# A change to a kernel

A Trainium2 kernel in Tile for eight cores. Each change is traced through the code before it is run; then its result is given, and at the end why.

## The inputs

From the reference program:

~~~python
D_MODEL = 1024
BATCH = 1
SEQ = 512
DEPTH = 1
D_MIX = D_MODEL
D_HG = D_MIX // 2
HG_HEAD_DIM = 128
HG_HEADS = D_HG // HG_HEAD_DIM
D_RG = D_MIX - D_HG
RG_BLOCKS = 8
RG_BLOCK_DIM = D_RG // RG_BLOCKS
RG_CONV_W = 4
RG_CONV_LEFT = RG_CONV_W // 2
RG_C = 8.0
D_FF = 2816
CHUNK = 64
EPS = 1e-6
N_MOD = 9
IN_COLS = 5 * D_HG + 2 * D_RG
kernel_name = "hymba_hgrn2_rglru_macaron_adaln"
~~~

The reference program's inputs, by name, type and shape, before any split over the cores:

~~~text
x: bfloat16 [1, 512, 1024]
c: bfloat16 [1, 1024]
w_ada: bfloat16 [1, 1024, 9216]
b_ada: bfloat16 [1, 9216]
ffn1_norm: bfloat16 [1, 1024]
ffn1_w1: bfloat16 [1, 1024, 2816]
ffn1_w3: bfloat16 [1, 1024, 2816]
ffn1_w2: bfloat16 [1, 2816, 1024]
mix_norm: bfloat16 [1, 1024]
w_in: bfloat16 [1, 1024, 3584]
hg_lb_fwd: bfloat16 [2, 512]
hg_lb_bwd: bfloat16 [2, 512]
hg_out_norm: bfloat16 [1, 128]
rg_conv_w: bfloat16 [1, 4, 512]
rg_conv_b: bfloat16 [1, 512]
rg_wa_fwd: bfloat16 [1, 8, 64, 64]
rg_ba_fwd: bfloat16 [1, 512]
rg_wx_fwd: bfloat16 [1, 8, 64, 64]
rg_bx_fwd: bfloat16 [1, 512]
rg_lam_fwd: bfloat16 [1, 512]
rg_wa_bwd: bfloat16 [1, 8, 64, 64]
rg_ba_bwd: bfloat16 [1, 512]
rg_wx_bwd: bfloat16 [1, 8, 64, 64]
rg_bx_bwd: bfloat16 [1, 512]
rg_lam_bwd: bfloat16 [1, 512]
w_out: bfloat16 [1, 1024, 1024]
ffn2_norm: bfloat16 [1, 1024]
ffn2_w1: bfloat16 [1, 1024, 2816]
ffn2_w3: bfloat16 [1, 1024, 2816]
ffn2_w2: bfloat16 [1, 2816, 1024]
final_norm: bfloat16 [1024]
~~~

## The kernel

This version passes the check below. Parts that the changes do not touch are left out, as marked.

~~~python
import numpy as np
import ml_dtypes
from concourse import mybir
import concourse.bass as bass
F32 = mybir.dt.float32
BF = mybir.dt.bfloat16
U8 = mybir.dt.uint8
AF = mybir.ActivationFunctionType
OP = mybir.AluOpType
ET = mybir.EngineType
G8 = [list(range(8))]
EPS = 1e-6
W8 = ("core_a", "core_b", "hbm")
NPBF = ml_dtypes.bfloat16
LV = 7
LNEXP = "natural_log_exp_and_others"
EXPTH = "exp_and_others"
SILUSET = "silu_and_others"
def input_shard_spec():
    s = {
        "x": (None, W8, None), "c": (None, W8), "w_ada": (None, W8, None),
        "ffn1_w1": (None, None, W8), "ffn1_w3": (None, None, W8), "ffn1_w2": (None, W8, None),
# ... lines 23 to 32 left out
def _tables():
    i = np.arange(128)
    u, t = i[:, None], i[None, :]
    X = u ^ t
# ... lines 37 to 63 left out
def _static():
    i = np.arange(128)
    ident = (i[:, None] == i[None, :]).astype(np.float32)
    dup = ((i[:, None] % 64) == (i[None, :] % 64)).astype(np.float32)
    return np.concatenate([ident, dup, np.ones((128, 128), np.float32)], 1).astype(NPBF)
def kernel(tc, ins, outs):
    with tc.manual_schedule(engines={ET.Activation, ET.PE, ET.DVE, ET.SP, ET.Pool}):
        _body(tc, ins, outs)
def _body(tc, ins, outs):
    nc = tc.nc
    V, S, P, T, Q = nc.vector, nc.scalar, nc.gpsimd, nc.tensor, nc.sync
# ... lines 75 to 87 left out
    ):
        ring = [0]
        def psum(name="p", dt=F32, shape=(128, 512), pool=None):
            if pool is None:
                pool = (psp, pse, pss_, psp, pse, pss_, psp)[ring[0] % 7]
                ring[0] += 1
            return pool.tile(list(shape), dt, name=name, tag="p")
        def warm(n, rhs, pool=None):
            d = psum("pw", pool=pool) if pool else ps1.tile([128, 512], F32, name="po")
            for _ in range(n):
                T.matmul(d[:], lhsT=rhs[:, 0:128], rhs=rhs, start=True, stop=True)
        kp = lambda ap: ap.rearrange("(k p) c -> p k c", p=128)
        rows = lambda ap: ap.rearrange("(j p) -> j p", p=128)
        zer = sb.tile([128, 512], BF, name="zer")
        st1 = sb.tile([32, 128], BF, name="st1")
        st2 = sb.tile([128, 128], BF, name="st2")
# ... lines 104 to 106 left out
        stat = sb.tile([128, 384], BF, name="stat")
        ident, dup, ones = stat[:, 0:128], stat[:, 128:256], stat[:, 256:384]
        xo = sb.tile([64, 1024], BF, name="xo")
        stc = sb.tile([1, 128], BF, name="stc")
        S.dma_start(out=stat[:], in_=stat_d[:, :])
        Q.dma_start(out=xo[:], in_=ins["x"][0])
        wadaA = sb.tile([128, 2048], BF, name="wadaA", tag="wg")
        Q.dma_start(out=wadaA[:], in_=ins["w_ada"][0, :, 0:2048])
        w1, w3, w2 = [None, None], [None, None], [None, None]
        def load_ffn(n, gate=None):
            f = "ffn%d_" % (n + 1)
            w1[n] = sb.tile([128, 8, 352], BF, name=f + "w1", tag="w1")
            w3[n] = sb.tile([128, 8, 352], BF, name=f + "w3", tag="w3")
            w2[n] = sb.tile([128, 3, 1024], BF, name=f + "w2", tag="w2")
            if gate is not None:
                for w in (w1[n], w3[n], w2[n]):
                    V.tensor_copy(w[0:1, 0, 0:1], gate)
            r1, r3 = kp(ins[f + "w1"][0]), kp(ins[f + "w3"][0])
            for k in (slice(0, 2), slice(2, 4), slice(4, 8)) if n == 0 else (slice(0, 4), slice(4, 8)):
                if n == 0 and k.start == 4:
                    yield
                Q.dma_start(out=w1[n][:, k, :], in_=r1[:, k, :])
                Q.dma_start(out=w3[n][:, k, :], in_=r3[:, k, :])
            if n == 0:
                yield
            Q.dma_start(out=w2[n][:, 0:2, :], in_=kp(ins[f + "w2"][0, 0:256]))
            Q.dma_start(out=w2[n][0:96, 2, :], in_=ins[f + "w2"][0, 256:352])
        loads1 = load_ffn(0)
        next(loads1)
        pid = Q.partition_id()
        head = pid // 2
        dr = pid % 2
        mhalf = sb.tile([128, 1], F32, name="mhalf")
        epst = sb.tile([128, 2], F32, name="epst")
        P.memset(mhalf[:], -0.5)
        P.memset(epst[:, 0:1], EPS)
        P.memset(epst[:, 1:2], 1e-18)
        P.dma_start(out=stc[:], in_=ins["c"][0:1, :])
        P.dma_start(out=st1[16:24, :], in_=rows(ins["ffn1_norm"][0]))
        P.dma_start(out=st1[0:16, :], in_=rows(ins["b_ada"][0, 0:2048]))
        P.dma_start(out=st2[8:16, :], in_=rows(ins["mix_norm"][0]))
        P.dma_start(out=st2[16:24, :], in_=rows(ins["ffn2_norm"][0]))
        Q.dma_start(out=st2[64:120, :], in_=rows(ins["b_ada"][0, 2048:9216]))
        Q.dma_start(out=st2[33:35, :], in_=ins["hg_lb_fwd"][:, bass.ds(head * 128, 128)])
        Q.dma_start(out=st2[35:37, :], in_=ins["hg_lb_bwd"][:, bass.ds(head * 128, 128)])
        for a in (0, 64):
            Q.dma_start(out=st2[40:44, a:a + 64], in_=ins["rg_conv_w"][0])
            Q.dma_start(out=st2[44:45, a:a + 64], in_=ins["rg_conv_b"][0:1, :])
        def mods_mm(w, a, b, name, recv=True):
            n = b - a
            pm = psum("pm" + name)
            for j in range(n):
                T.matmul(pm[:, j:j + 1], lhsT=w[:, (a + j) * 128:(a + j + 1) * 128], rhs=cs[:], start=True, stop=True)
            mine = sb.tile([128, n], F32, name="mm" + name)
            V.tensor_copy(mine[:], pm[:, 0:n])
            return mine, sb.tile([128, 8, n], F32, name="me" + name) if recv else None
        def mods_sum(m, ev, bias):
            V.tensor_reduce(m, ev[:].rearrange("p r j -> p j r"), mybir.AxisListType.X, OP.add)
            V.tensor_tensor(m, m, bias, OP.add)
        ssq = sb.tile([64, 2], F32, name="ssq")
        mse = sb.tile([64, 1], F32, name="mse")
        rst = sb.tile([64, 1], F32, name="rst")
        dg = sb.tile([64, 64], BF, name="dg")
        xT = sb.tile([128, 8, 8, 64], BF, name="xT", tag="fe")
        xnT = sb.tile([128, 8, 64], BF, name="xnT")
        evA_ = sb.tile([128, 8, 16], F32, name="meA")
        with tc.collective(replica_groups=G8, shared_outs=[evA_[:], xT[:]], sems=5, stream="m") as cc:
            S.preload_act_table_set(SILUSET)
            warm(8, zer[:])
            scr = wk.tile([64, 1024], BF, name="scr", tag="za")
            S.activation(scr[:, 0:512], xo[:, 0:512], AF.Square, accum_out=ssq[:, 0:1])
            V.scalar_tensor_tensor(scr[:, 512:1024], xo[:, 512:1024], 1.0, xo[:, 512:1024], OP.mult, OP.mult, accum_out=ssq[:, 1:2])
            V.scalar_tensor_tensor(mse[:], ssq[:, 0:1], 1024.0 * EPS, ssq[:, 1:2], OP.add, OP.add)
            P.tensor_tensor(rst[:], mse[:], mhalf[0:64, 0:1], OP.pow)
            P.dma_start(out=st2[24:32, :], in_=rows(ins["final_norm"]))
# ... lines 182 to 184 left out
            cs = sb.tile([128, 1], BF, name="cs")
# ... lines 186 to 193 left out
            v1 = sb.tile([128, 24], F32, name="v1")
# ... lines 195 to 199 left out
            for i in range(4):
                d = xT[:, 2 * i:2 * i + 2]
                w_.append((cc.remote_dma_broadcast_einops(d, xnT[:, 2 * i:2 * i + 2, :], remote_sem=cc.sems[i],
                                                          repeat="R p d t -> S p d R t"), d))
            for s_, (inc, d) in zip([cc.sems[4]] + list(cc.sems[0:4]), w_):
                cc.wait_inc(s_, inc, acquire=[d])
        V.tensor_copy(v1[:], p1[:, 0:24])
        V.tensor_copy(w1[0][0:1, 4, 0:1], mineA[0:1, 0:1])
        V.tensor_copy(w3[0][0:1, 4, 0:1], mineA[0:1, 0:1])
        warm(6, zer[:])
        ga1 = sb.tile([128, 8], F32, name="ga1")
        evA = sb.tile([128, 16], F32, name="evA")
        mods_sum(evA[:], evA_, v1[:, 0:16])
        V.scalar_tensor_tensor(ga1[:], evA[:, 8:16], 1.0, v1[:, 16:24], OP.add, OP.mult)
        wa = sb.tile([128, 128], BF, name="wa")
        wx = sb.tile([128, 128], BF, name="wx")
        rxp = sb.tile([128, 516], BF, name="rxp")
        Vv = sb.tile([128, 4, 128], BF, name="Vv")
        V0 = sb.tile([128, 4, 128], BF, name="V0")
        V1 = sb.tile([128, 4, 128], BF, name="V1")
        f3 = sb.tile([128, 3, 512], BF, name="f3")
        Sin = sb.tile([128, 4, 128], BF, name="Sin")
# ... lines 222 to 224 left out
        next(loads1)
        wadaB = sb.tile([128, 7168], BF, name="wadaB", tag="wbig")
        Q.dma_start(out=wadaB[:, 0:3072], in_=ins["w_ada"][0, :, 2048:5120])
        for _ in loads1:
            pass
        for i, d in enumerate(("fwd", "bwd")):
            for j, nm in enumerate(("ba", "bx", "lam")):
                Q.dma_start(out=st2[37 + j:38 + j, 64 * i:64 * i + 64], in_=ins["rg_%s_%s" % (nm, d)][0:1, :])
        Q.dma_start(out=wadaB[:, 3072:7168], in_=ins["w_ada"][0, :, 5120:9216])
        win = sb.tile([128, 8, 512], BF, name="win")
        winr = kp(ins["w_in"][0])
        Q.dma_start(out=win[:, :, 128:256], in_=winr[:, :, bass.ds(dr * 512 + head * 128 + 512, 128)])
        Q.dma_start(out=win[:, :, bass.ds(dr * 64 + 384, 64)], in_=winr[:, :, bass.ds(pid * 64 + 3072, 64)])
        Q.dma_start(out=win[:, :, bass.ds(448 - dr * 64, 64)], in_=winr[:, :, bass.ds(pid * 64 + 2560, 64)])
        Q.dma_start(out=win[:, :, 0:128], in_=winr[:, :, bass.ds(head * 128, 128)])
        tabs = sb.tile([128, ntab], BF, name="tabs")
        Q.dma_start(out=tabs[:], in_=tabs_d.rearrange("d p c -> p d c")[:, bass.ds(dr, 1), :].rearrange("p d c -> p (d c)"))
        msk = sb.tile([128, 8, 64], U8, name="msk")
        Q.dma_start(out=msk[:].rearrange("p l t -> p (l t)"), in_=mask_d.rearrange("d p c -> p d c")[:, bass.ds(dr, 1), :].rearrange("p d c -> p (d c)"))
        for tl, nm in ((wa, "wa"), (wx, "wx")):
            Q.dma_start(out=tl[0:64, 0:64], in_=ins["rg_%s_fwd" % nm][0, 0])
            Q.dma_start(out=tl[64:128, 64:128], in_=ins["rg_%s_bwd" % nm][0, 0])
        Q.dma_start(out=win[:, :, 256:384], in_=winr[:, :, bass.ds(head * 128 + 1536, 128)])
        h1 = sb.tile([128, 8, 512], BF, name="h1", tag="hev")
# ... lines 249 to 256 left out
        MT = [(0, 128), (128, 128), (256, 96)]
        PC = [(0, 2), (2, 4), (4, 6), (6, 7), (7, 8)]
        def ffn_up(n, rhs, ksplit, mid=None, late=None, after=None):
            hid = sb.tile([128, 3, 512], BF, name="hid%d" % n, tag="hid")
            acc = [(psum("pa"), psum("pb")) for _ in MT]
            def mm(mi, which, k):
                m0, mw = MT[mi]
                w = (w1, w3)[which][n]
                T.matmul(acc[mi][which][0:mw, :], lhsT=w[:, k, m0:m0 + mw], rhs=rhs(k), start=(k == 0), stop=(k == 7))
# ... lines 266 to 271 left out
            for mi, (m0, mw) in enumerate(MT):
# ... lines 273 to 276 left out
                sl = wk.tile([128, 512], BF, name="sl")
# ... lines 278 to 280 left out
                else:
                    rsb, bias = late
                    za = wk.tile([128, 512], F32, name="za", tag="za")
                    V.tensor_tensor(za[0:mw], pa[0:mw, :], rsb[0:mw], OP.mult)
                    S.activation(sl[0:mw], za[0:mw], AF.Silu, bias=bias[0:mw, mi:mi + 1])
                    zb = wk.tile([128, 512], BF, name="zb")
# ... lines 287 to 291 left out
        def residual(xold, sums, gate, ga, name, send, lag=2, filler=None, defer=None):
            xnew = sb.tile([128, 8, 64], F32, name="x" + name, tag="xres" + name[-1])
            xg = sb.tile([128, 8, 64], BF, name="xg" + name, tag="xg")
            sq = wk.tile([128, 8, 64], BF, name="sq")
            rr = sb.tile([128, 1, 64], BF, name="rr" + name)
            pss = ps1.tile([128, 64], F32, name="po")
            def ss(a, b):
                for d in range(a, b):
                    T.matmul(pss[:], lhsT=ones, rhs=sq[:, d, :], start=(d == 0), stop=(d == 7))
# ... lines 301 to 314 left out
            def end():
# ... lines 316 to 319 left out
                ms = wk.tile([128, 64], F32, name="ms")
# ... lines 321 to 323 left out
                if filler:
                    sg_ = sb.tile([1, 1, 64], BF, name="sg_")
# ... lines 326 to 333 left out
        class Gather:
            def __init__(self, name, pieces, tag):
                self.ev = sb.tile([128, 8, 8, 64], BF, name="hev" + name, tag=tag)
                self.er = sb.tile([128, 1, 8, 64], BF, name="her" + name)
                self.eg = sb.tile([1, 1, 8, 64], BF, name="heg" + name)
                self.pieces, self.incs = pieces, []
                self.outs = [self.ev[:], self.er[:], self.eg[:]]
                self.n = len(pieces) + 2
            def start(self, cc, sems):
                self.cc, self.sems = cc, sems
            def send(self, t, a, b):
                dst = self.er[:] if a is None else self.eg[:] if a == "rms" else self.ev[:, a:b]
                src = t[:] if b is None else t[:, a:b, :]
                inc = self.cc.remote_dma_broadcast_einops(dst, src, remote_sem=self.sems[len(self.incs)],
                                                          repeat="R p d t -> S p d R t")
                self.incs.append((inc, dst))
            @property
            def hv(self):
                return self.ev[:].rearrange("p d r t -> p d (r t)")
            def finish(self, part=slice(None)):
                for s_, (inc, dst) in list(zip(self.sems, self.incs))[part]:
                    self.cc.wait_inc(s_, inc, acquire=[dst])
                f = lambda ap: ap.rearrange("p d r t -> p d (r t)")
                return f(self.ev[:]), f(self.er[:])
        def ffn_out(n, hid, xold, gate, ga, name, before, filler, gat):
            before()
            rcv = [sb.tile([128, 8, b - a, 64], BF, name="yrcv%d" % a, tag="yrcv%d" % a) for a, b in PC]
            snd = [sb.tile([128, b - a, 512], BF, name="ysnd%d" % a, tag="ysnd%d" % a) for a, b in PC]
            evc = filler[4]
            with tc.collective(replica_groups=G8, shared_outs=[r[:] for r in rcv] + gat.outs + [evc[:]], sems=len(PC) + gat.n + 1, stream="y") as cc:
                incs = []
                pys = {}
                gat.start(cc, cc.sems[len(PC):])
                def mm(dt, k):
                    if dt not in pys:
                        pys[dt] = psum("py")
                    mw = MT[k][1]
                    T.matmul(pys[dt][:], lhsT=w2[n][0:mw, k, dt * 128:(dt + 1) * 128], rhs=hid[0:mw, k, :],
                             start=(k == 0), stop=(k == 2))
                for dt in range(3):
                    mm(dt, 0)
                    mm(dt, 1)
                for q, (a, b) in enumerate(PC):
                    for dt in range(a, b):
                        for k in range(2 if dt < 3 else 0, 3):
                            mm(dt, k)
                        py, to, sc_ = pys[dt], snd[q][:, dt - a, :], gate[:, dt:dt + 1]
                        if dt in (2, 4, 6, 7):
                            S.activation(to, py[:], AF.Copy, scale=sc_)
                        else:
                            V.tensor_scalar(to, py[:], sc_, None, OP.mult)
                    incs.append(cc.remote_dma_broadcast_einops(rcv[q][:], snd[q][:], remote_sem=cc.sems[q],
                                                               rearrange="R p d (S t) -> S p R d t"))
                for q in range(len(PC)):
                    cc.wait_inc(cc.sems[q], incs[q], acquire=[rcv[q][:]])
                mine, ev = filler[3](), evc
                inc = cc.remote_dma_broadcast_einops(ev[:], mine[:], remote_sem=cc.sems[len(PC) + gat.n], repeat="R p f -> S p R f")
                cc.wait_inc(cc.sems[len(PC) + gat.n], inc, acquire=[ev[:]])
                def sums():
                    for q, (a, b) in enumerate(PC):
                        pr = psum("pr", F32, (128, (b - a) * 64), pool=pss_)
                        if q >= 2:
                            filler[0](q - 2)
                        for r in range(8):
                            T.matmul(pr[:], lhsT=ident, rhs=rcv[q][:, r].rearrange("p d t -> p (d t)"), start=(r == 0), stop=(r == 7))
                        yield a, b, pr
                xnew, xg, rr = residual(xold, sums(), None, ga, name, gat.send, filler=filler)
                return (xnew, xg, rr) + gat.finish(slice(1, None))
        def ffn_final(n, hid, xold, gate, ga):
            snd = [sb.tile([128, 8, 4, 32], BF, name="zsnd%d" % i, tag="ysnd%d" % (2 * i) if i < 3 else "zsnd3") for i in range(4)]
            rcv = [sb.tile([128, 8, 4, 32], BF, name="zrcv%d" % i, tag="yrcv%d" % (2 * i) if i < 3 else "zrcv3") for i in range(4)]
            fin = [sb.tile([128, 256], BF, name="fin%d" % s_) for s_ in range(2)]
            fe2 = sb.tile([128, 2, 8, 256], BF, name="fe2", tag="fe")
            fe = [fe2[:, s_] for s_ in range(2)]
            fr = [sb.tile([128, 8, 1], F32, name="fr%d" % s_) for s_ in range(2)]
            rs = [sb.tile([128, 1], F32, name="rsf%d" % s_) for s_ in range(2)]
            xn = sb.tile([128, 4, 4, 32], F32, name="xn", tag="xn")
            xf = [sb.tile([128, 2, 32, 4], BF, name="xf%d" % s_) for s_ in range(2)]
            sq = [sb.tile([128, 2, 4, 32, 4], BF, name="sqf%d" % s_) for s_ in range(2)]
# ... lines 413 to 415 left out
            with tc.collective(replica_groups=G8, shared_outs=[t[:] for t in rcv + fr] + fe, sems=10, stream="y") as cc:
                sems, incs = list(cc.sems), []
                pys = {}
                def mm(s_, dt, k):
                    if (s_, dt) not in pys:
                        pys[s_, dt] = psum("py", F32, (128, 256))
                    mw = MT[k][1]
                    T.matmul(pys[s_, dt][:], lhsT=w2[n][0:mw, k, dt * 128:(dt + 1) * 128], rhs=hv_[k][0:mw, s_],
                             start=(k == 0), stop=(k == 2))
                def bcast(dst, src, pat, **kw):
                    i = len(incs)
                    incs.append((cc.remote_dma_broadcast_einops(dst, src, remote_sem=sems[i], **{pat[0]: pat[1]}), dst))
# ... lines 428 to 442 left out
                for i in range(4):
                    cc.wait_inc(sems[i], incs[i][0], acquire=[rcv[i][:]])
                def total(i):
                    s_, c = i // 2, i % 2
                    pr = psum("pr", F32, (128, 128), pool=pss_)
                    for r in range(8):
                        T.matmul(pr[:], lhsT=ident, rhs=rcv[i][:, r].rearrange("p q t -> p (q t)"), start=(r == 0), stop=(r == 7))
                    x_ = xn[:, i]
                    V.tensor_tensor(x_, pr[:].rearrange("p (q t) -> p q t", t=32), xo_[:, c, s_], OP.add)
                    V.tensor_tensor(xf[s_][:, c].rearrange("p t q -> p q t"), x_, gao[:, c].unsqueeze(2).broadcast_to([128, 4, 32]), OP.mult)
                    S.activation(sq[s_][:, c], x_.unsqueeze(3).broadcast_to([128, 4, 32, 4]), AF.Square)
                def spread(i):
                    s_, cs_ = i // 2, slice(i % 2 * 128, i % 2 * 128 + 128)
                    pt = psum("pfin", BF, (128, 128), pool=psp)
                    T.transpose(pt[:], xf[s_][:, i % 2].rearrange("p t q -> p (t q)"), ident)
                    V.tensor_copy(fin[s_][:, cs_], pt[:])
                    bcast(fe[s_][:, :, cs_], fin[s_][:, cs_], ("repeat", "R p f -> S p R f"))
                def norm(s_):
                    ps_ = psum("pq_", F32, (128, 1), pool=pse)
                    for c in range(2):
                        for q in range(4):
                            T.matmul(ps_[:], lhsT=sq[s_][:, c, q].rearrange("p t e -> p (t e)"), rhs=ones[:, 0:1],
                                     start=(c == 0 and q == 0), stop=(c == 1 and q == 3))
                    ms = wk.tile([128, 1], F32, name="ms1")
                    S.activation(ms[:], ps_[:], AF.Ln, scale=1.0 / 1024, bias=epst[:, 0:1])
                    S.activation(rs[s_][:], ms[:], AF.Exp, scale=-0.5)
                    bcast(fr[s_][:], rs[s_][:], ("repeat", "R p f -> S p R f"))
                ov = out[0].rearrange("(r s t) (q f) -> s (t q) r f", s=2, t=32, q=4)
                def store(s_):
                    for i in range(4 + 3 * s_, 7 + 3 * s_):
                        cc.wait_inc(sems[i], incs[i][0], acquire=[incs[i][1]])
                    for r0, r1 in ((0, 2), (2, 8)):
                        for r in range(r0, r1):
                            if r < 5:
                                V.tensor_scalar(fe[s_][:, r, :], fe[s_][:, r, :], fr[s_][:, r, :], None, OP.mult)
                            else:
                                S.activation(fe[s_][:, r, :], fe[s_][:, r, :], AF.Copy, scale=fr[s_][:, r, :])
                        Q.dma_start(out=ov[s_][:, r0:r1, :], in_=fe[s_][:, r0:r1, :])
# ... lines 481 to 492 left out
        v2 = sb.tile([128, 120], F32, name="v2")
        xcur = sb.tile([128, 8, 64], F32, name="x0T", tag="xres0")
        hb = sb.tile([128, 2], F32, name="hb")
        gnh = sb.tile([128, 1], F32, name="gnh")
        lbd = sb.tile([128, 2], F32, name="lbd")
        cdiag = sb.tile([128, 4, 128], BF, name="cdiag")
        tb = lambda i, n=1: tabs[:, i * 128:(i + n) * 128]
        def mid():
            pxo = psum("pxo", BF, (128, 512))
            for k in range(8):
                T.transpose(pxo[:, k * 64:(k + 1) * 64], xo[:, k * 128:(k + 1) * 128], ident[0:64, 0:64])
            V.tensor_copy(xcur[:].rearrange("p d t -> p (d t)"), pxo[:])
            p2 = psum("pst2", BF, (128, 128))
            T.transpose(p2[:], st2[:], ident)
            V.tensor_copy(v2[:], p2[:, 0:120])
            V.tensor_scalar(hb[:], v2[:, 37:39], 0.5, None, OP.mult)
            V.tensor_scalar(gnh[:], v2[:, 32:33], 0.5, None, OP.mult)
            V.tensor_tensor(lbd[:], v2[:, 33:36:2], v2[:, 34:37:2], OP.subtract)
        mb1 = []
        def mid0():
            mine, ev = mods_mm(wadaB, 0, 24, "b")
            with tc.collective(replica_groups=G8, shared_outs=[ev[:]], sems=1, stream="mb") as cc:
                inc = cc.remote_dma_broadcast_einops(ev[:], mine[:], remote_sem=cc.sems[0], repeat="R p f -> S p R f")
                cc.wait_inc(cc.sems[0], inc, acquire=[ev[:]])
            mb1.append(ev)
        hid = ffn_up(0, lambda k: h1[:, k, :], 4, (mid0, mid))
        nlam = sb.tile([128, 1], F32, name="nlam")
        S.activation(nlam[:], v2[:, 39:40], AF.Softplus, scale=-1.0)
        S.preload_act_table_set(LNEXP)
        lbe_ = sb.tile([128, 2], F32, name="lbe_")
        S.activation(lbe_[:], lbd[:], AF.Exp)
        lbs = sb.tile([128, 2], F32, name="lbs")
        lb = sb.tile([128, 1], F32, name="lb")
        c2 = sb.tile([128, 2], F32, name="c2")
        nc4 = sb.tile([128, 1], F32, name="nc4")
        hsn = sb.tile([128, 2], F32, name="hsn")
        gm = sb.tile([128, 4, 8], F32, name="gm")
        rxm = sb.tile([128, 1], F32, name="rxm")
        cwm = sb.tile([128, 4], F32, name="cwm")
        evB = sb.tile([128, 56], F32, name="evB")
        def before_sums():
            mods_sum(evB[:, 0:24], mb1[0], v2[:, 64:88])
            V.tensor_scalar(gm[:, 3, :], evB[:, 0:8], 0.5, None, OP.mult)
            V.scalar_tensor_tensor(gm[:, 0, :], evB[:, 16:24], 1.0, v2[:, 8:16], OP.add, OP.mult)
            V.tensor_copy(sh23[:, 0, :], evB[:, 8:16])
        def params():
            V.tensor_scalar(lbe_[:], lbe_[:], 1.0, None, OP.add)
            V.reciprocal(lbs[:], lbe_[:])
            V.tensor_copy(lb[:], lbs[:, bass.ds(vdr, 1)])
            V.tensor_scalar(c2[:, 0:1], lb[:], -0.5, 0.5, OP.mult, OP.add)
            V.tensor_scalar(c2[:, 1:2], lb[:], -0.25, 0.25, OP.mult, OP.add)
            V.tensor_scalar(nc4[:], lb[:], 0.25, -0.25, OP.mult, OP.add)
            V.tensor_copy(rxm[:], tabs[:, 1408:1409])
            V.tensor_scalar(cwm[:], v2[:, 40:44], rxm[:], None, OP.mult)
            for j in range(4):
                V.tensor_scalar(cdiag[:, j, :], dup, cwm[:, j:j + 1], None, OP.mult)
        mb2 = [sb.tile([128, 8, 32], F32, name="mec")]
        def extra():
            return mods_mm(wadaB, 24, 56, "c", False)[0]
        def params2():
            mods_sum(evB[:, 24:56], mb2[0], v2[:, 88:120])
            V.tensor_scalar(hsn[:, 0:1], nlam[:, 0:1], -4.0, None, OP.mult)
            V.tensor_scalar(hsn[:, 1:2], nlam[:, 0:1], 4.0, None, OP.mult)
            V.scalar_tensor_tensor(gm[:, 1, :], evB[:, 40:48], 1.0, v2[:, 16:24], OP.add, OP.mult)
            V.tensor_scalar(gm[:, 2, :], evB[:, 48:56], 0.5, None, OP.mult)
            V.tensor_copy(sh23[:, 1, :], evB[:, 32:40])
        sh23 = sb.tile([128, 2, 8], BF, name="sh23")
        brow = sb.tile([1, 128], BF, name="brow")
        fb = sb.tile([128, 3], F32, name="fb")
        pfb = [None]
        PJ = [("pf", 128), ("prg", 384), ("pq", 0)]
        def shift_mm(i):
            if pfb[0] is None:
                pfb[0] = psum("pfb", F32, (128, 3), pool=pse)
            c0 = PJ[i][1]
            for k in range(8):
                T.matmul(pfb[0][:, i:i + 1], lhsT=win[:, k, c0:c0 + 128], rhs=sh23[:, 0, k:k + 1], start=(k == 0), stop=(k == 7))
        pjs = {}
        def pj(i, k):
            nm, c0 = PJ[i]
            if i not in pjs:
                pjs[i] = psum(nm, pool=psp)
            T.matmul(pjs[i][:], lhsT=win[:, k, c0:c0 + 128], rhs=g2.hv[:, k, :], start=(k == 0), stop=(k == 7))
        def early():
            g2.finish(slice(0, 1))
            for i in range(3):
                pj(i, 0)
        def late_ops():
            V.tensor_scalar(fb[:, 0:1], pfb[0][:, 0:1], 0.5, None, OP.mult)
            V.tensor_copy(fb[:, 1:3], pfb[0][:, 1:3])
            params()
            params2()
        g2 = Gather("2", PC, "hev")
        xcur, xg, rr, hv, er = ffn_out(0, hid, xcur, gm[:, 3, :], gm[:, 0, :], "1", before_sums, (shift_mm, early, late_ops, extra, mb2[0]), g2)
        RS = er[:, 0, :]
        SG = g2.eg[:].rearrange("p d r t -> p (d r t)")
        S.preload_act_table_set(EXPTH)
        ho = sb.tile([128, 8, 64], BF, name="ho")
        P.tensor_tensor(ho[:], xg[:], rr[:, 0:1, :].broadcast_to([128, 8, 64]), OP.mult)
        P.tensor_tensor(ho[:], ho[:], sh23[:, 0, :].unsqueeze(2).broadcast_to([128, 8, 64]), OP.add)
        wout = sb.tile([128, 8, 1024], BF, name="wout", tag="wbig")
        def proj(c0, name):
            pp = psum(name)
            for k in range(8):
                T.matmul(pp[:], lhsT=win[:, k, c0:c0 + 128], rhs=hv[:, k, :], start=(k == 0), stop=(k == 7))
            return pp
        flat = lambda t: t[:].rearrange("p c v -> p (c v)")
        osnd = [sb.tile([128, 512], BF, name="osnd%d" % i) for i in range(2)]
        rc = [sb.tile([128, 8, 64], BF, name="orcv%d" % i) for i in range(2)]
        g3 = Gather("3", [(0, 1), (1, 2), (2, 4), (4, 6), (6, 8)], "hev2")
        with tc.collective(replica_groups=G8, shared_outs=[r[:] for r in rc] + g3.outs, sems=2 + g3.n, stream="o") as cc:
            incs = {}
            g3.start(cc, cc.sems[2:])
            def send(i):
                incs[i] = cc.remote_dma_broadcast_einops(rc[i][:], osnd[i][:], remote_sem=cc.sems[i],
                                                         rearrange="R p (S t) -> S p R t")
            def expo(lv):
                pe = psum("pe", pool=pse)
                for c in range(4):
                    T.matmul(pe[:, c * 128:(c + 1) * 128], lhsT=lg[:, c, :], rhs=tb(lv), start=True, stop=True)
                E = sb.tile([128, 512], BF, name="E%d" % lv)
                S.activation(E[:], pe[:], AF.Exp)
                return E
            def scores(get_k, get_q, cross):
                pS = psum("pS", F32, (128, 256), pool=pss_)
                for c in range(4):
                    for h in range(2):
                        g = 1 - h if cross else h
                        ks = slice(c * 128 + h * 64, c * 128 + h * 64 + 64)
                        qs = slice(c * 128 + g * 64, c * 128 + g * 64 + 64)
                        T.matmul(pS[h * 64:(h + 1) * 64, c * 64:(c + 1) * 64], lhsT=get_k[:, ks], rhs=get_q[:, qs],
                                 start=True, stop=True)
                return pS
            mb = lambda i: msk[:, i, :].unsqueeze(1).broadcast_to([128, 4, 64])
            p3 = lambda p: p[:].rearrange("p (c t) -> p c t", t=64)
            qk = sb.tile([128, 3, 512], BF, name="qk")
            qT, kT = qk[:, 0, :], qk[:, 1, :]
            A = sb.tile([128, 2, 4, 64], BF, name="A")
            EE, MM, SS = {}, {}, {}
            def mk(lv, eng=V, dr_=None):
                m = 1 << lv
                MM[lv] = sb.tile([128, 512], BF, name="M%d" % lv)
                win2 = lambda t: t[:].rearrange("p a t -> p (a t)")[:, bass.ds((1 - (vdr if dr_ is None else dr_)) * 512, 1024)]
                for h in range(2):
                    v = lambda t: t.rearrange("p (b h i) -> p b h i", h=2, i=m)[:, :, h, :]
                    half = slice(h * 512, (h + 1) * 512)
                    e = EE[lv][:] if lv else win2(f3)[:, half]
                    eng.tensor_tensor(v(MM[lv][:]), v(e), v(win2(qk)[:, half]), OP.mult)
            def sc(lv):
                SS[lv] = scores(MM[lv], MM[lv], lv == 6)
            def put(lv):
                if lv == 6:
                    V.tensor_tensor(A[:, 1], p3(SS[lv]), mb(7), OP.mult)
                else:
                    V.copy_predicated(A[:, 0], mb(lv + 1), p3(SS[lv]))
# ... lines 648 to 654 left out
            zf = sb.tile([128, 512], F32, name="zf", tag="t1")
            V.tensor_tensor(zf[:], pf[:], RS, OP.mult)
            fth = sb.tile([128, 512], F32, name="fth", tag="t2")
            S.activation(fth[:], zf[:], AF.Tanh, scale=0.5, bias=fb[:, 0:1])
            wg = sb.tile([128, 8, 512], BF, name="wg", tag="wg")
            for w in (wg, wout):
                V.tensor_copy(w[0:1, 0, 0:1], er[0:1, 0, 0:1])
            Q.dma_start(out=wg[:], in_=winr[:, :, 2048:2560])
            Q.dma_start(out=wout[:], in_=kp(ins["w_out"][0]))
            for _ in load_ffn(1, gate=er[0:1, 0, 0:1]):
                pass
            S.preload_act_table_set(LNEXP)
            f1 = sb.tile([128, 512], F32, name="f1", tag="t3")
            V.tensor_scalar(f1[:], fth[:], 1.0, 1e-18, OP.add, OP.max)
            lgT = sb.tile([128, 512], BF, name="lgT")
# ... lines 670 to 673 left out
            zr = sb.tile([128, 512], BF, name="zr")
# ... lines 675 to 677 left out
            gx2 = sb.tile([128, 512], F32, name="gx2")
# ... lines 679 to 685 left out
            lg = sb.tile([128, 4, 128], BF, name="lg")
            V.tensor_copy(flat(lg), plg[:])
            zq = sb.tile([128, 512], BF, name="zq")
# ... lines 689 to 694 left out
            xc = sb.tile([128, 512], BF, name="xc")
            S.activation(xc[0:64, :], pc[0:64, :], AF.Identity, bias=v2[0:64, 44:45])
            S.activation(xc[64:128, ::-1], pc[64:128, :], AF.Identity, bias=v2[64:128, 44:45])
            qth = sb.tile([128, 512], BF, name="qth")
# ... lines 699 to 706 left out
            pv = ps1.tile([128, 512], F32, name="po")
            def values(c):
                for k in range(8):
                    T.matmul(pv[:, c * 128:(c + 1) * 128], lhsT=hv[:, k, c * 128:(c + 1) * 128], rhs=win[:, k, 256:384],
                             start=(k == 0), stop=False)
                T.matmul(pv[:, c * 128:(c + 1) * 128], lhsT=SG[:, c * 128:(c + 1) * 128], rhs=brow[:], start=False, stop=True)
# ... lines 713 to 719 left out
            tr = sb.tile([128, 512], F32, name="tr", tag="t2")
            S.activation(tr[:], pr_[:], AF.Tanh, scale=0.5, bias=hb[:, 0:1])
            ti = sb.tile([128, 512], BF, name="ti")
            S.activation(ti[:], pi_[:], AF.Tanh, scale=0.5, bias=hb[:, 1:2])
            eR = sb.tile([128, 512], BF, name="eR")
# ... lines 725 to 736 left out
            kh = sb.tile([128, 4, 128], BF, name="kh")
            V.tensor_tensor(flat(kh), eR[:], pk[:], OP.mult)
            gth = sb.tile([128, 512], F32, name="gth", tag="t1")
            S.activation(gth[:], gx2[:], AF.Tanh, scale=0.7978845608028654)
            gel = sb.tile([128, 512], BF, name="gel")
            aa = sb.tile([128, 512], F32, name="aa", tag="t3")
            S.activation(aa[:], tr[:], AF.Exp, scale=hsn[:, 0:1], bias=hsn[:, 0:1])
            a2 = sb.tile([128, 512], F32, name="a2")
# ... lines 745 to 750 left out
            ix = sb.tile([128, 512], BF, name="ix")
# ... lines 752 to 756 left out
            sc(5)
# ... lines 758 to 765 left out
            th_ = sb.tile([128, 512], F32, name="th_")
            S.activation(th_[:], tr[:], AF.Tanh, scale=hsn[:, 1:2], bias=hsn[:, 1:2])
            gth2 = sb.tile([128, 256], F32, name="gth2")
# ... lines 769 to 774 left out
            pD = ps1.tile([128, 4], F32, name="po")
# ... lines 776 to 778 left out
            D = sb.tile([128, 4], F32, name="D")
            S.activation(D[:], pD[:], AF.Exp)
            phys = [vdr * (3 - 2 * i) + i for i in range(4)]
            Sst = sb.tile([128, 3, 128], F32, name="Sst")
# ... lines 783 to 786 left out
            sq_ = sb.tile([128, 512], BF, name="sq_")
# ... lines 788 to 790 left out
            def shift3(w):
                for mi, (m0, mw) in enumerate(MT):
                    for k in range(8):
                        T.matmul(pb3[0:mw, w * 3 + mi:w * 3 + mi + 1], lhsT=(w1, w3)[w][1][:, k, m0:m0 + mw], rhs=sh23[:, 1, k:k + 1],
                                 start=(k == 0), stop=(k == 7))
            warm(2, zer[:], pse)
            shift3(0)
            P.tensor_scalar(gth[:], gth[:], 1.0, None, OP.add)
            P.tensor_tensor(gel[:], gth[:], gx, OP.mult)
            V.tensor_copy(Sst[:, 0:1, :], pU3[:, bass.ds(phys[0], 1), :])
            for i in range(1, 3):
                V.tensor_copy(Sin[:, bass.ds(phys[i], 1), :], Sst[:, i - 1:i, :])
# ... lines 803 to 811 left out
            uu = sb.tile([128, 512], BF, name="uu")
            V.tensor_tensor(uu[:], sq_[:], ix[:], OP.mult)
            hh = sb.tile([128, 512], BF, name="hh")
            V.tensor_tensor_scan(hh[:], aa[:], uu[:], 0.0, OP.mult, OP.add)
            sc(2)
            EC = expo(7)
# ... lines 818 to 821 left out
            Qh = sb.tile([128, 512], BF, name="Qh")
# ... lines 823 to 828 left out
            sg = sb.tile([128, 4, 64], F32, name="sg")
            V.scalar_tensor_tensor(sg[:].rearrange("p h t -> p (h t)"), gth2[:], 1.0, pgo[:], OP.add, OP.mult)
            r5 = [r[:].rearrange("p (h e) t -> p h e t", e=2) for r in rc]
            om = sb.tile([128, 2, 4, 64], BF, name="om")
            po = ps1.tile([128, 512], F32, name="po")
# ... lines 834 to 844 left out
            b3 = sb.tile([128, 6], F32, name="b3")
            P.memset(b3[:], 0.0)
            for w in range(2):
                S.copy(b3[:, w * 3:w * 3 + 2], pb3[:, w * 3:w * 3 + 2])
                S.copy(b3[0:96, w * 3 + 2:w * 3 + 3], pb3[0:96, w * 3 + 2:w * 3 + 3])
            cc.wait_inc(cc.sems[1], incs[1], acquire=[rc[1][:]])
            V.tensor_scalar(sg[:], sg[:], gnh[:], None, OP.mult)
            V.tensor_tensor(om[:, 1], r5[1][:, :, 0, :], r5[1][:, :, 1, :], OP.add)
            cc.wait_inc(cc.sems[0], incs[0], acquire=[rc[0][:]])
            V.tensor_tensor(om[:, 0], r5[0][:, :, 0, :], r5[0][:, :, 1, :], OP.add)
            so = sb.tile([128, 4, 64], BF, name="so")
# ... lines 856 to 860 left out
            def wo(dt, half):
                for k in range(half * 4, half * 4 + 4):
                    r_ = og[:, k, :] if k < 4 else om[:, 1, k - 4, :]
                    T.matmul(pyo[dt // 2][:, dt % 2 * 64:dt % 2 * 64 + 64], lhsT=wout[:, k, dt * 128:(dt + 1) * 128], rhs=r_,
                             start=False, stop=(dt % 2 == 1 and half == 0 and k == 3))
# ... lines 866 to 869 left out
            mo = sb.tile([128, 256], F32, name="mo")
            S.activation(mo[:], pso[:], AF.Ln, scale=1.0 / 128, bias=epst[:, 0:1])
            ro = sb.tile([128, 256], F32, name="ro")
            S.activation(ro[:], mo[:], AF.Exp, scale=-0.5)
            og = sb.tile([128, 4, 64], BF, name="og")
# ... lines 875 to 877 left out
            def mix_sums():
                for q in range(4):
                    wo(2 * q, 0)
                    wo(2 * q + 1, 0)
                    if q == 0:
                        yield 0, 1, pyo[0][:, 0:64]
                        yield 1, 2, pyo[0][:, 64:128]
                    else:
                        yield 2 * q, 2 * q + 2, pyo[q]
# ... lines 887 to 889 left out
            def rest():
                after[0]()
                S.preload_act_table_set(SILUSET)
                g3.finish(slice(5, 6))
# ... lines 894 to 897 left out
~~~

## The check

Each version is built for the chip and then run in the instruction-level simulator with its race detector on. The run must end, and the outputs must be finite and agree with the reference within bounds. A version can fail by a data race, a semaphore race, a deadlock, NaN or inf, wrong values, a read of memory that it has not written, or a refusal by the build. The simulator fills memory that was never written with NaN and refuses most reads of bytes that still belong to an earlier tile. Tile gives a tile its slot at its first write; tiles of one tag take their slots in the order in which the code first writes them, while other ready work may be reordered; a deadlock over slots is found when the kernel is built. The race detector takes semaphore waits and drains, with what follows from them, as order. Queue order serves between TensorE's matmuls and transposes, except in the row-tile case below; on another engine it does not order a compute instruction's write after an earlier compute instruction's read, whatever the distance. It also counts as data races, when nothing orders them, two engines on one PSUM bank and 32-partition quadrant, reads included; two matmuls from different row tiles of one tiling mode into one bank and quadrant; and two Pool instructions in which different Q7 cores both read or both write the same 16 partitions, the cores being counted from each operand's start partition. A wait on an engine's compute instruction covers its earlier compute instructions. Most reads of SBUF or PSUM bytes last written under another tensor's name are refused, padding included.

## Change 1, to the kernel above

~~~diff
--- before.py
+++ after.py
@@ -122,8 +122,8 @@
                 for w in (w1[n], w3[n], w2[n]):
                     V.tensor_copy(w[0:1, 0, 0:1], gate)
             r1, r3 = kp(ins[f + "w1"][0]), kp(ins[f + "w3"][0])
-            for k in (slice(0, 2), slice(2, 4), slice(4, 8)) if n == 0 else (slice(0, 4), slice(4, 8)):
-                if n == 0 and k.start == 4:
+            for k in (slice(0, 1), slice(1, 3), slice(3, 4), slice(4, 8)) if n == 0 else (slice(0, 4), slice(4, 8)):
+                if n == 0 and k.start == 3:
                     yield
                 Q.dma_start(out=w1[n][:, k, :], in_=r1[:, k, :])
                 Q.dma_start(out=w3[n][:, k, :], in_=r3[:, k, :])
@@ -142,35 +142,35 @@
         P.memset(epst[:, 0:1], EPS)
         P.memset(epst[:, 1:2], 1e-18)
         P.dma_start(out=stc[:], in_=ins["c"][0:1, :])
-        P.dma_start(out=st1[16:24, :], in_=rows(ins["ffn1_norm"][0]))
-        P.dma_start(out=st1[0:16, :], in_=rows(ins["b_ada"][0, 0:2048]))
-        P.dma_start(out=st2[8:16, :], in_=rows(ins["mix_norm"][0]))
-        P.dma_start(out=st2[16:24, :], in_=rows(ins["ffn2_norm"][0]))
-        Q.dma_start(out=st2[64:120, :], in_=rows(ins["b_ada"][0, 2048:9216]))
-        Q.dma_start(out=st2[33:35, :], in_=ins["hg_lb_fwd"][:, bass.ds(head * 128, 128)])
-        Q.dma_start(out=st2[35:37, :], in_=ins["hg_lb_bwd"][:, bass.ds(head * 128, 128)])
-        for a in (0, 64):
-            Q.dma_start(out=st2[40:44, a:a + 64], in_=ins["rg_conv_w"][0])
-            Q.dma_start(out=st2[44:45, a:a + 64], in_=ins["rg_conv_b"][0:1, :])
-        def mods_mm(w, a, b, name, recv=True):
-            n = b - a
-            pm = psum("pm" + name)
-            for j in range(n):
-                T.matmul(pm[:, j:j + 1], lhsT=w[:, (a + j) * 128:(a + j + 1) * 128], rhs=cs[:], start=True, stop=True)
-            mine = sb.tile([128, n], F32, name="mm" + name)
-            V.tensor_copy(mine[:], pm[:, 0:n])
-            return mine, sb.tile([128, 8, n], F32, name="me" + name) if recv else None
-        def mods_sum(m, ev, bias):
-            V.tensor_reduce(m, ev[:].rearrange("p r j -> p j r"), mybir.AxisListType.X, OP.add)
-            V.tensor_tensor(m, m, bias, OP.add)
-        ssq = sb.tile([64, 2], F32, name="ssq")
-        mse = sb.tile([64, 1], F32, name="mse")
-        rst = sb.tile([64, 1], F32, name="rst")
-        dg = sb.tile([64, 64], BF, name="dg")
+        evA_ = sb.tile([128, 8, 16], F32, name="meA")
         xT = sb.tile([128, 8, 8, 64], BF, name="xT", tag="fe")
-        xnT = sb.tile([128, 8, 64], BF, name="xnT")
-        evA_ = sb.tile([128, 8, 16], F32, name="meA")
         with tc.collective(replica_groups=G8, shared_outs=[evA_[:], xT[:]], sems=5, stream="m") as cc:
+            P.dma_start(out=st1[16:24, :], in_=rows(ins["ffn1_norm"][0]))
+            P.dma_start(out=st1[0:16, :], in_=rows(ins["b_ada"][0, 0:2048]))
+            P.dma_start(out=st2[8:16, :], in_=rows(ins["mix_norm"][0]))
+            P.dma_start(out=st2[16:24, :], in_=rows(ins["ffn2_norm"][0]))
+            Q.dma_start(out=st2[64:120, :], in_=rows(ins["b_ada"][0, 2048:9216]))
+            Q.dma_start(out=st2[33:35, :], in_=ins["hg_lb_fwd"][:, bass.ds(head * 128, 128)])
+            Q.dma_start(out=st2[35:37, :], in_=ins["hg_lb_bwd"][:, bass.ds(head * 128, 128)])
+            for a in (0, 64):
+                Q.dma_start(out=st2[40:44, a:a + 64], in_=ins["rg_conv_w"][0])
+                Q.dma_start(out=st2[44:45, a:a + 64], in_=ins["rg_conv_b"][0:1, :])
+            def mods_mm(w, a, b, name, recv=True):
+                n = b - a
+                pm = psum("pm" + name)
+                for j in range(n):
+                    T.matmul(pm[:, j:j + 1], lhsT=w[:, (a + j) * 128:(a + j + 1) * 128], rhs=cs[:], start=True, stop=True)
+                mine = sb.tile([128, n], F32, name="mm" + name)
+                V.tensor_copy(mine[:], pm[:, 0:n])
+                return mine, sb.tile([128, 8, n], F32, name="me" + name) if recv else None
+            def mods_sum(m, ev, bias):
+                V.tensor_reduce(m, ev[:].rearrange("p r j -> p j r"), mybir.AxisListType.X, OP.add)
+                V.tensor_tensor(m, m, bias, OP.add)
+            ssq = sb.tile([64, 2], F32, name="ssq")
+            mse = sb.tile([64, 1], F32, name="mse")
+            rst = sb.tile([64, 1], F32, name="rst")
+            dg = sb.tile([64, 64], BF, name="dg")
+            xnT = sb.tile([128, 8, 64], BF, name="xnT")
             S.preload_act_table_set(SILUSET)
             warm(8, zer[:])
             scr = wk.tile([64, 1024], BF, name="scr", tag="za")
@@ -204,8 +204,8 @@
             for s_, (inc, d) in zip([cc.sems[4]] + list(cc.sems[0:4]), w_):
                 cc.wait_inc(s_, inc, acquire=[d])
         V.tensor_copy(v1[:], p1[:, 0:24])
-        V.tensor_copy(w1[0][0:1, 4, 0:1], mineA[0:1, 0:1])
-        V.tensor_copy(w3[0][0:1, 4, 0:1], mineA[0:1, 0:1])
+        for w in (w1[0], w3[0]):
+            V.tensor_copy(w[0:1, 3:5, 0:1], mineA[0:1, 0:2].unsqueeze(2))
         warm(6, zer[:])
         ga1 = sb.tile([128, 8], F32, name="ga1")
         evA = sb.tile([128, 16], F32, name="evA")
@@ -222,20 +222,19 @@
         for t in (wa, wx, rxp, V0, V1, Sin):
             P.memset(t[:], 0.0)
         P.memset(f3[:, 1, :], 1.0)
+        for i, d in enumerate(("fwd", "bwd")):
+            for j, nm in enumerate(("ba", "bx", "lam")):
+                P.dma_start(out=st2[37 + j:38 + j, 64 * i:64 * i + 64], in_=ins["rg_%s_%s" % (nm, d)][0:1, :])
         next(loads1)
-        wadaB = sb.tile([128, 7168], BF, name="wadaB", tag="wbig")
-        Q.dma_start(out=wadaB[:, 0:3072], in_=ins["w_ada"][0, :, 2048:5120])
+        wadaB = sb.tile([128, 3072], BF, name="wadaB", tag="wbig")
+        Q.dma_start(out=wadaB[:], in_=ins["w_ada"][0, :, 2048:5120])
         for _ in loads1:
             pass
-        for i, d in enumerate(("fwd", "bwd")):
-            for j, nm in enumerate(("ba", "bx", "lam")):
-                Q.dma_start(out=st2[37 + j:38 + j, 64 * i:64 * i + 64], in_=ins["rg_%s_%s" % (nm, d)][0:1, :])
-        Q.dma_start(out=wadaB[:, 3072:7168], in_=ins["w_ada"][0, :, 5120:9216])
         win = sb.tile([128, 8, 512], BF, name="win")
         winr = kp(ins["w_in"][0])
         Q.dma_start(out=win[:, :, 128:256], in_=winr[:, :, bass.ds(dr * 512 + head * 128 + 512, 128)])
-        Q.dma_start(out=win[:, :, bass.ds(dr * 64 + 384, 64)], in_=winr[:, :, bass.ds(pid * 64 + 3072, 64)])
-        Q.dma_start(out=win[:, :, bass.ds(448 - dr * 64, 64)], in_=winr[:, :, bass.ds(pid * 64 + 2560, 64)])
+        Q.dma_start(out=win[:, :, 384:448], in_=winr[:, :, bass.ds(pid * 64 + 3072 - dr * 512, 64)])
+        Q.dma_start(out=win[:, :, 448:512], in_=winr[:, :, bass.ds(pid * 64 + 2560 + dr * 512, 64)])
         Q.dma_start(out=win[:, :, 0:128], in_=winr[:, :, bass.ds(head * 128, 128)])
         tabs = sb.tile([128, ntab], BF, name="tabs")
         Q.dma_start(out=tabs[:], in_=tabs_d.rearrange("d p c -> p d c")[:, bass.ds(dr, 1), :].rearrange("p d c -> p (d c)"))
@@ -359,8 +358,7 @@
             before()
             rcv = [sb.tile([128, 8, b - a, 64], BF, name="yrcv%d" % a, tag="yrcv%d" % a) for a, b in PC]
             snd = [sb.tile([128, b - a, 512], BF, name="ysnd%d" % a, tag="ysnd%d" % a) for a, b in PC]
-            evc = filler[4]
-            with tc.collective(replica_groups=G8, shared_outs=[r[:] for r in rcv] + gat.outs + [evc[:]], sems=len(PC) + gat.n + 1, stream="y") as cc:
+            with tc.collective(replica_groups=G8, shared_outs=[r[:] for r in rcv] + gat.outs, sems=len(PC) + gat.n, stream="y") as cc:
                 incs = []
                 pys = {}
                 gat.start(cc, cc.sems[len(PC):])
@@ -386,9 +384,6 @@
                                                                rearrange="R p d (S t) -> S p R d t"))
                 for q in range(len(PC)):
                     cc.wait_inc(cc.sems[q], incs[q], acquire=[rcv[q][:]])
-                mine, ev = filler[3](), evc
-                inc = cc.remote_dma_broadcast_einops(ev[:], mine[:], remote_sem=cc.sems[len(PC) + gat.n], repeat="R p f -> S p R f")
-                cc.wait_inc(cc.sems[len(PC) + gat.n], inc, acquire=[ev[:]])
                 def sums():
                     for q, (a, b) in enumerate(PC):
                         pr = psum("pr", F32, (128, (b - a) * 64), pool=pss_)
@@ -546,16 +541,18 @@
             V.tensor_scalar(cwm[:], v2[:, 40:44], rxm[:], None, OP.mult)
             for j in range(4):
                 V.tensor_scalar(cdiag[:, j, :], dup, cwm[:, j:j + 1], None, OP.mult)
-        mb2 = [sb.tile([128, 8, 32], F32, name="mec")]
-        def extra():
-            return mods_mm(wadaB, 24, 56, "c", False)[0]
         def params2():
-            mods_sum(evB[:, 24:56], mb2[0], v2[:, 88:120])
             V.tensor_scalar(hsn[:, 0:1], nlam[:, 0:1], -4.0, None, OP.mult)
             V.tensor_scalar(hsn[:, 1:2], nlam[:, 0:1], 4.0, None, OP.mult)
-            V.scalar_tensor_tensor(gm[:, 1, :], evB[:, 40:48], 1.0, v2[:, 16:24], OP.add, OP.mult)
-            V.tensor_scalar(gm[:, 2, :], evB[:, 48:56], 0.5, None, OP.mult)
-            V.tensor_copy(sh23[:, 1, :], evB[:, 32:40])
+        evC = sb.tile([128, 8, 32], F32, name="evC")
+        def params3():
+            for h in (4, 2, 1):
+                P.tensor_tensor(evC[:, 0:h], evC[:, 0:h], evC[:, h:2 * h], OP.add)
+            P.tensor_tensor(evB[:, 24:56], evC[:, 0], v2[:, 88:120], OP.add)
+            P.tensor_scalar(gm[:, 1, :], evB[:, 40:48], 1.0, None, OP.add)
+            P.tensor_tensor(gm[:, 1, :], gm[:, 1, :], v2[:, 16:24], OP.mult)
+            P.tensor_scalar(gm[:, 2, :], evB[:, 48:56], 0.5, None, OP.mult)
+            P.tensor_copy(sh23[:, 1, :], evB[:, 32:40])
         sh23 = sb.tile([128, 2, 8], BF, name="sh23")
         brow = sb.tile([1, 128], BF, name="brow")
         fb = sb.tile([128, 3], F32, name="fb")
@@ -583,7 +580,7 @@
             params()
             params2()
         g2 = Gather("2", PC, "hev")
-        xcur, xg, rr, hv, er = ffn_out(0, hid, xcur, gm[:, 3, :], gm[:, 0, :], "1", before_sums, (shift_mm, early, late_ops, extra, mb2[0]), g2)
+        xcur, xg, rr, hv, er = ffn_out(0, hid, xcur, gm[:, 3, :], gm[:, 0, :], "1", before_sums, (shift_mm, early, late_ops), g2)
         RS = er[:, 0, :]
         SG = g2.eg[:].rearrange("p d r t -> p (d r t)")
         S.preload_act_table_set(EXPTH)
@@ -600,9 +597,9 @@
         osnd = [sb.tile([128, 512], BF, name="osnd%d" % i) for i in range(2)]
         rc = [sb.tile([128, 8, 64], BF, name="orcv%d" % i) for i in range(2)]
         g3 = Gather("3", [(0, 1), (1, 2), (2, 4), (4, 6), (6, 8)], "hev2")
-        with tc.collective(replica_groups=G8, shared_outs=[r[:] for r in rc] + g3.outs, sems=2 + g3.n, stream="o") as cc:
+        with tc.collective(replica_groups=G8, shared_outs=[r[:] for r in rc] + [evC[:]] + g3.outs, sems=3 + g3.n, stream="o") as cc:
             incs = {}
-            g3.start(cc, cc.sems[2:])
+            g3.start(cc, cc.sems[3:])
             def send(i):
                 incs[i] = cc.remote_dma_broadcast_einops(rc[i][:], osnd[i][:], remote_sem=cc.sems[i],
                                                          rearrange="R p (S t) -> S p R t")
@@ -657,8 +654,10 @@
             fth = sb.tile([128, 512], F32, name="fth", tag="t2")
             S.activation(fth[:], zf[:], AF.Tanh, scale=0.5, bias=fb[:, 0:1])
             wg = sb.tile([128, 8, 512], BF, name="wg", tag="wg")
-            for w in (wg, wout):
+            wadaC = sb.tile([128, 1, 4096], BF, name="wadaC", tag="fe")
+            for w in (wadaC, wg, wout):
                 V.tensor_copy(w[0:1, 0, 0:1], er[0:1, 0, 0:1])
+            Q.dma_start(out=wadaC[:, 0], in_=ins["w_ada"][0, :, 5120:9216])
             Q.dma_start(out=wg[:], in_=winr[:, :, 2048:2560])
             Q.dma_start(out=wout[:], in_=kp(ins["w_out"][0]))
             for _ in load_ffn(1, gate=er[0:1, 0, 0:1]):
@@ -754,6 +753,9 @@
             S.copy(flat(Vv), pv[:])
             P.tensor_copy(V0[0:64], Vv[0:64])
             P.tensor_copy(V1[64:128], Vv[64:128])
+            mineC, _ = mods_mm(wadaC[:, 0], 0, 32, "c", False)
+            incC = cc.remote_dma_broadcast_einops(evC[:], mineC[:], remote_sem=cc.sems[2], repeat="R p f -> S p R f")
+            cc.wait_inc(cc.sems[2], incC, acquire=[evC[:]])
             sc(5)
             put(5)
             EE[3] = expo(3)
@@ -793,6 +795,7 @@
                     for k in range(8):
                         T.matmul(pb3[0:mw, w * 3 + mi:w * 3 + mi + 1], lhsT=(w1, w3)[w][1][:, k, m0:m0 + mw], rhs=sh23[:, 1, k:k + 1],
                                  start=(k == 0), stop=(k == 7))
+            params3()
             warm(2, zer[:], pse)
             shift3(0)
             P.tensor_scalar(gth[:], gth[:], 1.0, None, OP.add)
~~~

### Trace

1. The hunks in order.
 - `load_ffn`: n == 0 slices become 0:1, 1:3, 3:4, 4:8, with the yield at start 3.
 - `evA_` and `xT` (tag "fe") are created earlier. The collective "m" opens before the `st1`/`st2` loads, `mods_mm`, `mods_sum` and the small tiles.
 - The `w1[0]`/`w3[0]` gates now write `[0:1, 3:5, 0:1]` from `mineA[0:1, 0:2]`.
 - The `st2` rows 37 to 39 are loaded by `P`. `wadaB` shrinks to 3072 columns, tag "wbig".
 - Two `win` loads move the `dr` term from destination to source.
 - `ffn_out`: `evc`, its send, its wait and one semaphore go.
 - `params2` loses five operations; `params3` on `P` takes their work, with a new tile `evC`.
 - Collective "o" gains `evC` and a semaphore; `g3` starts at `sems[3:]`.
 - `wadaC` (tag "fe") is gated and loaded; `mods_mm` "c", its send and its wait come before `sc(5)`; `params3()` comes before `shift3(0)`.

2. Does the generator still load every k? The first `next` issues 0:1 and 1:3, then stops at start 3. The second `next` issues 3:4 and 4:8, then stops at the second `yield`. `for _ in loads1` issues both `w2` loads. For n == 1 the slices are 0:4 and 4:8 with no yield, as before. All eight k are covered, and the second `next` stands before `ffn_up` in the code.

3. Are the gate bytes legal and overwritten? The output `w[0:1, 3:5, 0:1]` is [1, 2, 1]; `mineA[0:1, 0:2].unsqueeze(2)` is [1, 2, 1]. It touches element 0 of k = 3 and of k = 4. Both are now late: 3:4 and 4:8 are issued after the gate, and each covers its gate byte. Neither k = 0, nor 1, nor 2 is touched after its load. The DMA overwrites the gate under the same tile, an order that Tile's tracking keeps. `mineA` is made in left-out lines inside the collective; its old reader took `mineA[0:1, 0:1]`, and it feeds the 16-column `evA_`, so column 1 exists.

4. Could moving loads inside the collective leave a name unset or a byte unwritten? `mods_mm`, `ssq`, `dg` and `xnT` are still defined before their first uses in the same function; `cs` is a closure variable set later, before any call. `st1` and `st2` receive the same rows by the same queues, and their readers come after. `P.dma_start(out=st2[24:32, :]...)` already sat in that block. `xT` and `evA_` only take their places earlier as shared outputs, and no other "fe" tile precedes `xT`.

5. The six `st2` loads by `P`: rows 37 + j for j = 0..2, columns 0:64 and 64:128, the same bytes as before. A plain copy with no cast or transpose is allowed from GpSimd. The reader is `T.transpose(p2[:], st2[:], ident)` in `mid`, later in the code, so it waits on these loads.

6. The `win` arithmetic. With dr = 0, columns 384:448 take pid*64 + 3072 and 448:512 take pid*64 + 2560, before and after. With dr = 1 the old code put 3072 + pid*64 at 448 and 2560 + pid*64 at 384. The new code puts 3072 − 512 + pid*64 = 2560 + pid*64 at 384 and 2560 + 512 + pid*64 at 448: identical. Bounds: a range analysis treating pid and dr separately gives at most 448 + 3072 + 64 = 3584 for the first and 448 + 2560 + 512 + 64 = 3584 for the second. `IN_COLS` is 3584. In bounds.

7. `wadaB` at 3072 columns: who reads past it? `mid0` takes `mods_mm(wadaB, 0, 24, ...)`, last column 24 × 128 = 3072. The only other reader, `extra`, is deleted with its call. The tag's size is still set by `wout`, 8192 elements.

8. Semaphores in `ffn_out`: len(PC) = 5, `gat.n` = 7, total 12. `gat.start` receives `sems[5:]`, seven of them; `send` runs for five pieces, `er` and `eg`, so indices 0 to 6. `finish(slice(1, None))` waits on 1 to 6, and `early` waits on 0. The removed wait went with its own send. `filler` now has entries 0, 1, 2; the printed uses of 3 and 4 are gone. `residual` is partly left out, yet the former `filler` passed there was the same tuple, whose 3 and 4 were consumed by the deleted block.

9. Semaphores in "o": 3 + 7 = 10. `rc[0]` and `rc[1]` use 0 and 1, `incC` uses 2, `g3` is given 3 to 9. `g3.finish(slice(5, 6))` indexes into `g3.sems`, so it moves with the offset. No semaphore has two sources of increments.

10. Slots of tag "fe": `xT` 8·8·64 = 4096 bf16, `wadaC` 4096, `fe2` 2·8·256 = 4096; the tag does not grow. First writes run `xT`, `wadaC`, `fe2`. Is `xT` still read when `wadaC` takes a slot? `xT` is an input of the first FFN stage; lines 249 to 256 are left out, but the gate `er` comes after that FFN, and the release is tracked. `wadaC` is last read by the 32 matmuls in `mods_mm`, far ahead of `ffn_final`, so `fe2` gets its slot without a cycle.

11. The `wadaC` operands: the gate `wadaC[0:1, 0, 0:1]` is [1, 1]; the load fills `wadaC[:, 0]`, [128, 4096], from columns 5120:9216, exactly 32 × 128. The matmul slices end at 4096. Old `wadaB` columns 3072:7168 held the same source, so j = 0..31 gives the former 24..55. `mineC` [128, 32] is broadcast into `evC` [128, 8, 32], with the pattern "R p f -> S p R f" used before.

12. Does `params3` read `evC` before it lands? `cc.wait_inc(cc.sems[2], incC, acquire=[evC[:]])` precedes it. Loop: h = 4 adds ranks 4..7 onto 0..3, h = 2 adds 2..3 onto 0..1, h = 1 adds 1 onto 0. Eight ranks summed. Input and output overlap exactly. Each step reads the previous one's bytes on the same partitions, starting at 0, so the same Q7 core owns them, and Tile's dependency serves anyway. All operands are in SBUF, none in PSUM. `tensor_scalar` with OP.add then `tensor_tensor` mult equals the old fused operation. Finite values, same formula.

13. Who reads `evB[:, 24:56]`, `gm[:, 1]`, `gm[:, 2]` or `sh23[:, 1]` between the old and new writing points? The printed reader of `sh23[:, 1]` is `shift3`, directly after `params3()`. `ffn_out` uses `gm` rows 3 and 0, and `ho` uses `sh23[:, 0]`. The mixer gate and row 1 of `gm` belong to the residual after the mixer, row 2 to `ffn_final`. Readers in left-out lines of the attention block cannot be seen.

14. Can the mid-collective wait deadlock? Each core sends `mineC` after its own matmuls and copy, none of which needs a peer's `evC`. Peers' readiness is the opening of "o", before any of it. `shift3(0)` on TensorE waits for Pool, and Pool waits for `incC` traffic already behind TensorE's earlier matmuls. No loop.

15. PSUM: `psum("pmc")` without a pool advances `ring`; one ring call leaves `ffn_out` and one enters before `sc(5)`, so ring calls in between land on the neighbouring pool. Printed neighbours `pr`, `pfb`, `pj`, `expo` and `scores` are pinned; `proj` is not, but it is never called, and the pool depths are left out. The new tile is short-lived: 32 matmuls, then `V.tensor_copy`. By then `pv` has been copied to `Vv`. Whether some pool is fully held there cannot be shown from the printed lines; it remains the one open point.

16. Space: `evC` is 8·32·4 = 1024 bytes per partition and replaces `mec` of the same size; nothing else grows.

17. Weighing: every printed access has its writer, wait and slot. The riskiest new access is `P` reading `evC`, closed by `cc.wait_inc(cc.sems[2], incC, acquire=[evC[:]])`; the residual risk is the shifted PSUM ring, which would surface as a slot deadlock at build. A pass is expected.

Verdict before the run: it passes the check (chance of passing: 80 in 100).

### Result

The version passed the check.

## Why change 1 passed

A near version deadlocked:

~~~text
concourse.bass_interp.DeadlockException: Deadlock detected!
Tile wadaC_691 (needed by I-692, InstTensorCopy from kernel.py::659) is waiting for a slot of tag 'hev2' of pool 'sb' (bufs=1); all of that tag's slots are held by hev3_657.
If the tiles on a line above must be live at the same time, raise bufs= for their tag or give some of them another tag.
Core 0, ins I-693, InstTensorCopy from kernel.py::659 deadlocked waiting for instruction I-692, InstTensorCopy from kernel.py::659 to start in instruction I-693
Core 0, ins I-694, InstTensorCopy from kernel.py::659 deadlocked waiting for instruction I-693, InstTensorCopy from kernel.py::659 to start in instruction I-694
[cut]
~~~

From that version to this one:

~~~diff
--- before.py
+++ after.py
@@ -655,5 +655,5 @@
             S.activation(fth[:], zf[:], AF.Tanh, scale=0.5, bias=fb[:, 0:1])
             wg = sb.tile([128, 8, 512], BF, name="wg", tag="wg")
-            wadaC = sb.tile([128, 1, 4096], BF, name="wadaC", tag="hev2")
+            wadaC = sb.tile([128, 1, 4096], BF, name="wadaC", tag="fe")
             for w in (wadaC, wg, wout):
                 V.tensor_copy(w[0:1, 0, 0:1], er[0:1, 0, 0:1])
~~~

The place that could most easily break is the slot of `wadaC`. Its first write is `V.tensor_copy(w[0:1, 0, 0:1], er[0:1, 0, 0:1])`, inside collective "o", so the last holder of its tag must be able to finish before it.

With `tag="fe"` the earlier tile is `xT`, which feeds the first FFN. The gate reads `er`, produced after that FFN, and the next tile, `fe2`, is first written in `ffn_final`, after the 32 matmuls of `mods_mm(wadaC[:, 0], 0, 32, "c", False)` have read `wadaC`. Holders follow one another without waiting on anything later. The lines that read `xT` are left out.

The near version differs only in `tag="hev2"`. That tag is `g3.ev`, named `hev3`, which is among the `shared_outs` of collective "o", opened before this copy. The message says the one slot (bufs=1) "are held by hev3_657" while I-692, the TensorCopy, waits; I-693 and I-694 queue behind it. `hev3` is filled and read only after the mixer, whose Vector work stands behind those copies, and the message shows that its slot was never released.

The rule, from the code and the message: a tile that shares a bufs=1 tag must not be first written ahead of an access to the earlier holder that itself stands behind that first write.

The `evC` read by `params3` is held by `acquire=[evC[:]]`.

On a chip. No chip run of this version is shown, and a pass in the simulator leaves that open.

The trace in hindsight. The forecast was right. Step 10 decided it: it ordered the first writes as `xT`, `wadaC`, `fe2` and found no cycle, which is what the near version's "hev2" lacks. Steps 3, 10, 13 and 15 rested partly on left-out lines: the making of `mineA`, the readers of `xT`, possible readers of the moved `evB`, `gm` and `sh23` values, and the PSUM pool depths. The pass settles, for the checker, the open PSUM-ring doubt of step 15 and the unseen readers of step 13. Step 17 named the `evC` read as the riskiest access, though the tag of `wadaC` was the closer call.

To carry over. When a new tile borrows the tag of a bufs=1 slot, list the first writes of that tag in code order, `shared_outs` of open collectives included, and check that no access to the holder, read or write, itself stands behind the new tile's first write.
